# Move the token-input and even-mixer constant loads to the scalar engine's queue, and place the first norm's statistics later

A Trainium2 kernel in raw Bass, reviewed for correctness before it was run.

## The reference

~~~python
import math
import jax, jax.numpy as jnp
from jax import lax
import numpy as np
D_MODEL = 1024
BATCH = 1
SEQ = 512
DEPTH = 2
N_MEM = 256
EPS = 1e-6
POOL_WINDOWS = (2, 4, 8, 16)
POOL_MAX_W = max(POOL_WINDOWS)
POOL_GROUPS = len(POOL_WINDOWS)
POOL_WIDTH = D_MODEL // 2
POOL_GROUP_DIM = POOL_WIDTH // POOL_GROUPS
SGU_WIDTH = D_MODEL // 2
SGU_GROUPS = 4
SGU_GROUP_DIM = SGU_WIDTH // SGU_GROUPS
SGU_CHUNK = 128
EVEN_IN = POOL_WIDTH + 2 * SGU_WIDTH
DIL_HEADS = 8
DIL_HEAD_DIM = 64
DIL_WIDTH = DIL_HEADS * DIL_HEAD_DIM
DIL_PAIRS = ((128, 1), (512, 4), (2048, 16))
DIL_BLOCK = 128
ROPE_THETA = 500000.0
ROPE_DIM = DIL_HEAD_DIM // 4
RET_HEADS = 4
RET_HEAD_DIM = 128
RET_WIDTH = RET_HEADS * RET_HEAD_DIM
RET_CHUNK = 128
RET_THETA = 10000.0
ODD_SIZES = (DIL_WIDTH, DIL_WIDTH, DIL_WIDTH, RET_WIDTH, RET_WIDTH, RET_WIDTH, RET_WIDTH)
ODD_IN = sum(ODD_SIZES)
XATTN_HEADS = 4
XATTN_HEAD_DIM = D_MODEL // XATTN_HEADS
D_FF = -(-8 * D_MODEL // (3 * 256)) * 256
N_EVEN = (DEPTH + 1) // 2
N_ODD = DEPTH // 2
kernel_name = "hybrid_pool_sgu_dilated_retention_block"
def rmsnorm(x, g):
    xf = x.astype(jnp.float32)
    y = xf * lax.rsqrt(jnp.mean(xf * xf, axis=-1, keepdims=True) + EPS)
    return (y * g.astype(jnp.float32)).astype(x.dtype)
def rotary(x, pos, rot_dim, theta):
    half = rot_dim // 2
    inv = 1.0 / jnp.power(jnp.float32(theta), jnp.arange(half, dtype=jnp.float32) / half)
    ang = pos.astype(jnp.float32)[:, None] * inv[None, :]
    cos = jnp.cos(ang)[None, :, None, :]
    sin = jnp.sin(ang)[None, :, None, :]
    xr = x[..., :rot_dim].astype(jnp.float32)
    x1, x2 = xr[..., :half], xr[..., half:]
    rot = jnp.concatenate([x1 * cos - x2 * sin, x1 * sin + x2 * cos], axis=-1).astype(x.dtype)
    return jnp.concatenate([rot, x[..., rot_dim:]], axis=-1)
def pool_mixer(a, w, scale):
    B, S, _ = a.shape
    ag = a.reshape(B, S, POOL_GROUPS, POOL_GROUP_DIM).astype(jnp.float32)
    cs = jnp.pad(jnp.cumsum(ag, axis=1), ((0, 0), (POOL_MAX_W, 0), (0, 0), (0, 0)))
    t = jnp.arange(S)
    outs = []
    for g, win in enumerate(POOL_WINDOWS):
        csg = cs[:, :, g]
        wsum = csg[:, POOL_MAX_W:] - csg[:, POOL_MAX_W - win:POOL_MAX_W - win + S]
        cnt = jnp.minimum(t + 1, win).astype(jnp.float32)[None, :, None]
        outs.append(wsum / cnt - ag[:, :, g])
    d = jnp.stack(outs, axis=2).astype(a.dtype)
    y = jnp.einsum('bsgc,gcd->bsgd', d, w)
    return y.reshape(B, S, POOL_WIDTH) * scale
def sgu_mixer(u, v, norm_g, w_s, b_s):
    B, S, _ = u.shape
    n = S // SGU_CHUNK
    vc = rmsnorm(v, norm_g).reshape(B, n, SGU_CHUNK, SGU_GROUPS, SGU_GROUP_DIM)
    causal = jnp.tril(jnp.ones((SGU_CHUNK, SGU_CHUNK), dtype=bool))
    ws = jnp.where(causal[None], w_s, jnp.zeros_like(w_s))
    mixed = jnp.einsum('gts,bnsgc->bntgc', ws, vc) + jnp.transpose(b_s)[None, None, :, :, None]
    return u * mixed.reshape(B, S, SGU_WIDTH)
def even_mixer(h, w_in, pool_w, pool_scale, sgu_norm, sgu_w, sgu_b, w_out):
    z = h @ w_in
    a = z[..., :POOL_WIDTH]
    uv = jax.nn.gelu(z[..., POOL_WIDTH:])
    u, v = uv[..., :SGU_WIDTH], uv[..., SGU_WIDTH:]
    ya = pool_mixer(a, pool_w, pool_scale)
    yb = sgu_mixer(u, v, sgu_norm, sgu_w, sgu_b)
    return jnp.concatenate([ya, yb], axis=-1) @ w_out
def dilated_branch(q, k, v, dil, steps):
    B, S, H, dh = q.shape
    L = -(-S // dil)
    L = -(-L // DIL_BLOCK) * DIL_BLOCK
    nb = L // DIL_BLOCK
    S_pad = L * dil
    pad = ((0, 0), (0, S_pad - S), (0, 0), (0, 0))
    def sub(t):
        t = jnp.pad(t, pad).reshape(B, L, dil, H, dh)
        return jnp.moveaxis(t, 2, 1).reshape(B, dil, nb, DIL_BLOCK, H, dh)
    def with_prev(t):
        prev = jnp.pad(t, ((0, 0), (0, 0), (1, 0), (0, 0), (0, 0), (0, 0)))[:, :, :-1]
        return jnp.concatenate([prev, t], axis=3)
    qs = sub(q)
    kk = with_prev(sub(k))
    vv = with_prev(sub(v))
    scores = jnp.einsum('brnqhd,brnkhd->brnhqk', qs, kk).astype(jnp.float32) * (dh ** -0.5)
    qi = jnp.arange(DIL_BLOCK)[:, None] + DIL_BLOCK
    ki = jnp.arange(2 * DIL_BLOCK)[None, :]
    dist = qi - ki
    band = (dist >= 0) & (dist <= steps)
    has_prev = (jnp.arange(nb) > 0)[:, None, None]
    mask = band[None] & (has_prev | (ki >= DIL_BLOCK)[None])
    scores = jnp.where(mask[None, None, :, None], scores, -jnp.inf)
    m = jnp.max(scores, axis=-1, keepdims=True)
    p = jnp.exp(scores - m)
    s = jnp.sum(p, axis=-1)
    o = jnp.einsum('brnhqk,brnkhd->brnqhd', p, vv.astype(jnp.float32))
    o = o / jnp.swapaxes(s, 3, 4)[..., None]
    lse = jnp.swapaxes(m[..., 0] + jnp.log(s), 3, 4)
    def unsub(t):
        t = t.reshape((B, dil, L) + t.shape[4:])
        t = jnp.moveaxis(t, 1, 2)
        return t.reshape((B, S_pad) + t.shape[3:])[:, :S]
    return unsub(o), unsub(lse)
def dilated_mixture(q, k, v, pos):
    q = rotary(q, pos, ROPE_DIM, ROPE_THETA)
    k = rotary(k, pos, ROPE_DIM, ROPE_THETA)
    outs, lses = [], []
    for window, dil in DIL_PAIRS:
        o, lse = dilated_branch(q, k, v, dil, window // dil)
        outs.append(o)
        lses.append(lse)
    wts = jax.nn.softmax(jnp.stack(lses, axis=0), axis=0)
    return jnp.einsum('gbsh,gbshd->bshd', wts, jnp.stack(outs, axis=0))
def retention(q, k, v, pos):
    B, S, H, dk = q.shape
    dv = v.shape[-1]
    C = RET_CHUNK
    n = S // C
    q = rotary(q, pos, dk, RET_THETA).astype(jnp.float32)
    k = rotary(k, pos, dk, RET_THETA).astype(jnp.float32) * (dk ** -0.5)
    v = v.astype(jnp.float32)
    gamma = 1.0 - jnp.power(2.0, -5.0 - jnp.arange(H, dtype=jnp.float32))
    log_g = jnp.log(gamma)
    qc = q.reshape(B, n, C, H, dk)
    kc = k.reshape(B, n, C, H, dk)
    vc = v.reshape(B, n, C, H, dv)
    idx = jnp.arange(C, dtype=jnp.float32)
    rel = idx[:, None] - idx[None, :]
    decay = jnp.where(rel[None] >= 0, jnp.exp(jnp.maximum(rel, 0.0)[None] * log_g[:, None, None]), 0.0)
    inner = jnp.einsum('bnihd,bnjhd->bnhij', qc, kc) * decay[None, None]
    y_inner = jnp.einsum('bnhij,bnjhe->bnihe', inner, vc)
    k_decay = jnp.exp((C - 1 - idx)[None, :] * log_g[:, None])
    q_decay = jnp.exp((idx + 1)[None, :] * log_g[:, None])
    chunk_kv = jnp.einsum('bnjhd,hj,bnjhe->bnhde', kc, k_decay, vc)
    g_chunk = jnp.exp(C * log_g)[None, :, None, None]
    def step(state, kv):
        return state * g_chunk + kv, state
    init = jnp.zeros((B, H, dk, dv), jnp.float32)
    _, prev = lax.scan(step, init, jnp.moveaxis(chunk_kv, 1, 0))
    prev = jnp.moveaxis(prev, 0, 1)
    y_cross = jnp.einsum('bnihd,bnhde,hi->bnihe', qc, prev, q_decay)
    y = (y_inner + y_cross).reshape(B, S, H, dv)
    mu = jnp.mean(y, axis=-1, keepdims=True)
    var = jnp.mean(jnp.square(y - mu), axis=-1, keepdims=True)
    return (y - mu) * lax.rsqrt(var + EPS)
def odd_mixer(h, pos, w_in, w_out):
    B, S, _ = h.shape
    z = h @ w_in
    cuts = [int(c) for c in np.cumsum(ODD_SIZES)[:-1]]
    cq, ck, cv, rq, rk, rv, rg = jnp.split(z, cuts, axis=-1)
    dshape = (B, S, DIL_HEADS, DIL_HEAD_DIM)
    rshape = (B, S, RET_HEADS, RET_HEAD_DIM)
    yc = dilated_mixture(cq.reshape(dshape), ck.reshape(dshape), cv.reshape(dshape), pos)
    yc = yc.reshape(B, S, DIL_WIDTH).astype(h.dtype)
    yr = retention(rq.reshape(rshape), rk.reshape(rshape), rv.reshape(rshape), pos)
    yd = jax.nn.silu(rg) * yr.reshape(B, S, RET_WIDTH).astype(h.dtype)
    return jnp.concatenate([yc, yd], axis=-1) @ w_out
def memory_cross_attention(h, mem_n, wq, wkv, wo):
    B, S, _ = h.shape
    M = mem_n.shape[1]
    q = (h @ wq).reshape(B, S, XATTN_HEADS, XATTN_HEAD_DIM)
    kv = (mem_n @ wkv).reshape(B, M, 2, XATTN_HEADS, XATTN_HEAD_DIM)
    k, v = kv[:, :, 0], kv[:, :, 1]
    s = jnp.einsum('bqhd,bkhd->bhqk', q, k).astype(jnp.float32) * (XATTN_HEAD_DIM ** -0.5)
    p = jax.nn.softmax(s, axis=-1).astype(v.dtype)
    o = jnp.einsum('bhqk,bkhd->bqhd', p, v).reshape(B, S, D_MODEL)
    return o @ wo
def swiglu(h, w_gate_up, w_down):
    gu = h @ w_gate_up
    g, u = gu[..., :D_FF], gu[..., D_FF:]
    return (jax.nn.silu(g) * u) @ w_down
def setup_inputs(seed: int = 0) -> dict:
    key = jax.random.key(seed)
    ks = iter(jax.random.split(key, 32))
    f32 = jnp.float32
    def normal(shape, fan_in):
        return jax.random.normal(next(ks), shape, f32) * (fan_in ** -0.5)
    def gain(shape):
        return 1.0 + 0.02 * jax.random.normal(next(ks), shape, f32)
    return {
        "x": jax.random.normal(next(ks), (BATCH, SEQ, D_MODEL), f32),
        "mem": jax.random.normal(next(ks), (BATCH, N_MEM, D_MODEL), f32),
        "even_mix_norm": gain((N_EVEN, D_MODEL)),
        "even_w_in": normal((N_EVEN, D_MODEL, EVEN_IN), D_MODEL),
        "pool_w": normal((N_EVEN, POOL_GROUPS, POOL_GROUP_DIM, POOL_GROUP_DIM), POOL_GROUP_DIM),
        "pool_scale": gain((N_EVEN, POOL_WIDTH)),
        "sgu_norm": gain((N_EVEN, SGU_WIDTH)),
        "sgu_w": normal((N_EVEN, SGU_GROUPS, SGU_CHUNK, SGU_CHUNK), SGU_CHUNK),
        "sgu_b": gain((N_EVEN, SGU_GROUPS, SGU_CHUNK)),
        "even_w_out": normal((N_EVEN, POOL_WIDTH + SGU_WIDTH, D_MODEL), POOL_WIDTH + SGU_WIDTH),
        "odd_mix_norm": gain((N_ODD, D_MODEL)),
        "odd_w_in": normal((N_ODD, D_MODEL, ODD_IN), D_MODEL),
        "odd_w_out": normal((N_ODD, DIL_WIDTH + RET_WIDTH, D_MODEL), DIL_WIDTH + RET_WIDTH),
        "xattn_norm": gain((DEPTH, D_MODEL)),
        "mem_norm": gain((DEPTH, D_MODEL)),
        "xattn_wq": normal((DEPTH, D_MODEL, D_MODEL), D_MODEL),
        "xattn_wkv": normal((DEPTH, D_MODEL, 2 * D_MODEL), D_MODEL),
        "xattn_wo": normal((DEPTH, D_MODEL, D_MODEL), D_MODEL),
        "ffn_norm": gain((DEPTH, D_MODEL)),
        "ffn_w_gate_up": normal((DEPTH, D_MODEL, 2 * D_FF), D_MODEL),
        "ffn_w_down": normal((DEPTH, D_FF, D_MODEL), D_FF),
        "final_norm": gain((D_MODEL,)),
    }
def reference(x, mem, even_mix_norm, even_w_in, pool_w, pool_scale, sgu_norm, sgu_w, sgu_b,
              even_w_out, odd_mix_norm, odd_w_in, odd_w_out, xattn_norm, mem_norm, xattn_wq,
              xattn_wkv, xattn_wo, ffn_norm, ffn_w_gate_up, ffn_w_down, final_norm):
    pos = jnp.arange(x.shape[1], dtype=jnp.int32)
    h = x
    for layer in range(DEPTH):
        i = layer // 2
        if layer % 2 == 0:
            h = h + even_mixer(rmsnorm(h, even_mix_norm[i]), even_w_in[i], pool_w[i], pool_scale[i],
                               sgu_norm[i], sgu_w[i], sgu_b[i], even_w_out[i])
        else:
            h = h + odd_mixer(rmsnorm(h, odd_mix_norm[i]), pos, odd_w_in[i], odd_w_out[i])
        h = h + memory_cross_attention(rmsnorm(h, xattn_norm[layer]), rmsnorm(mem, mem_norm[layer]),
                                       xattn_wq[layer], xattn_wkv[layer], xattn_wo[layer])
        h = h + swiglu(rmsnorm(h, ffn_norm[layer]), ffn_w_gate_up[layer], ffn_w_down[layer])
    return rmsnorm(h, final_norm)
_drawn_inputs = setup_inputs
def setup_inputs(seed=0):
    import zlib
    import numpy as np
    out = dict(_drawn_inputs(seed))
    spreads = {}
    factors = {'even_mix_norm': 3.057,
     'pool_scale': 4.463,
     'sgu_norm': 8.0,
     'sgu_b': 6.559,
     'odd_mix_norm': 4.555,
     'xattn_norm': 8.0,
     'mem_norm': 8.0,
     'ffn_norm': 3.24,
     'final_norm': 2.754}
    for name, (base, spread) in spreads.items():
        noise = np.random.default_rng([zlib.crc32(name.encode()), seed]).standard_normal(out[name].shape)
        drawn = base * np.exp(spread * noise) if base else spread * noise
        out[name] = __import__('jax').numpy.asarray(drawn.astype(out[name].dtype))
    for name, factor in factors.items():
        out[name] = (out[name] * factor).astype(out[name].dtype)
    return out
~~~

## The kernel before

This version passed the check below.

Parts that the change does not touch are left out, as marked.

~~~python
from contextlib import ExitStack
import numpy as np
import concourse.bass as bass
from concourse import mybir
F32 = mybir.dt.float32
F32R = mybir.dt.float32r
ACT = mybir.ActivationFunctionType
ALU = mybir.AluOpType
AX = mybir.AxisListType
P = 128
D = 1024
S = 512
M = 256
KT = D // P
TT = S // P
MT = M // P
DFF = 2816
FT = DFF // P
EPS = 1e-6
LAYERS = 2
RING = 4
LEAD = 3
UW = 1024
WINDOWS = (2, 4, 8, 16)
PAD = 16
DIL_H, RET_H, X_H = 8, 4, 4
DH = 64
NEG = -1e30
U_V, U_A, U_OUT0, U_MIX0 = 0, 4, 12, 20
U_DV, U_DQK, U_RV, U_RQK, U_RG, U_OUT1, U_MIX1 = 0, 4, 12, 16, 24, 28, 36
U_KV = 2 * KT
U_X = 2 * KT
F_DN, F_END = 2 * FT, 2 * FT + 3 * KT
KV_UNIT = (0, U_KV + U_MIX0 + U_X + F_END + U_MIX1)
MIX_UNIT = (U_KV, KV_UNIT[1] - U_MIX1)
X_UNIT = (U_KV + U_MIX0, KV_UNIT[1] + U_KV)
F_UNIT = tuple(u + U_X for u in X_UNIT)
UNITS = F_UNIT[1] + F_END
A_V, A_A, A_U, A_POOL, A_SGU, A_OUT0, A_MIX0 = 0, 4, 8, 12, 16, 20, 28
B_V, B_QK, B_RV, B_D, B_R, B_OUT1, B_MIX1 = 0, 4, 12, 16, 32, 36, 44
A_K, A_XV, A_KV = 0, 8, 12
A_Q, A_XO, A_O, A_X = 0, 8, 16, 24
A_DN, A_F = 2 * FT, 2 * FT + KT
KV_ACC = (0, A_KV + A_MIX0 + A_X + A_F + B_MIX1)
MIX_ACC = (A_KV, KV_ACC[1] - B_MIX1)
X_ACC = (A_KV + A_MIX0, KV_ACC[1] + A_KV)
F_ACC = tuple(a + A_X for a in X_ACC)
C_EVEN, C_ODD, C_XN, C_FN, C_MN, C_PS, C_ALL = 0, 8, 16, 32, 48, 64, 68
X_ORDER = (("xs", 0), ("xs", 1), ("xt", 0), ("xs", 2), ("xt", 1), ("xs", 3), ("xt", 2), ("xt", 3))
# ... lines 50 to 92 left out
BLOCK = {0: (0, 512), 1: (512, 384), 3: (896, 128), 2: (1024, 256)}
ROWS = {0: (0, 128), 1: (128, 256), 2: (384, 384), 3: (768, 512)}
def program(nc, d):
    who, aux_at = aux_plan()
    with ExitStack() as ctx:
        def sem(name):
            return ctx.enter_context(nc.semaphore(name))
        def fixed(name, shape, dt=F32):
            return ctx.enter_context(nc.sbuf_tensor(name, shape, dt))
# ... lines 102 to 108 left out
        y_lo = at("y_lo", 16, [P, KT, S], F32R)
        x_tok = at("x_tok", 0, [P, TT, D])
        mem_tok = at("mem_tok", 56, [P, MT, D])
        wsum = at("wsum", 8, [P, 3, PAD + S])
        a_pad = at("a_pad", 23.75, [P, 4, PAD + S])
        vn = at("vn", 32, [P, TT, S])
        uu = at("uu", 40, [P, 4, S])
        ws_t = at("ws_t", 80, [P, 4, P])
        pool_w = at("pool_w", 82, [P, 4, P])
        sgu_b = at("sgu_b", 84, [P, 4, P])
        sgu_g = at("sgu_g", 86, [P, S])
        mem_hi = at("mem_hi", 32, [P, KT, M], F32R)
        mem_lo = at("mem_lo", 40, [P, KT, M], F32R)
# ... lines 122 to 153 left out
        diag = tmp[:, 3, :]
        junk = tmp[:, 0:2, :].rearrange("p a b -> p (a b)")
        fin_g = memT[:, 0:KT // 2, :].rearrange("p a b -> p (a b)")
        sqsum = fixed("sqsum", [P, S])
# ... lines 158 to 161 left out
        vecs = fixed("vecs", [P, C_ALL])
        invcnt = fixed("invcnt", [P, 4, PAD])
        mean_w = fixed("mean_w", [P, 1])
        mexp = fixed("mexp", [P, TT])
        ssq = fixed("ssq", [P, TT])
        ssq_m = fixed("ssq_m", [P, MT])
        ssq_v = fixed("ssq_v", [P, TT])
# ... lines 169 to 181 left out
        accs = [ctx.enter_context(nc.psum_tensor(f"acc{i}", [P, 512], F32)) for i in range(4)]
        auxs = [ctx.enter_context(nc.psum_tensor(f"aux{i}", [P, 512], F32)) for i in range(4)]
# ... lines 184 to 194 left out
        vecs_in = sem("vecs_in")
        x_in = sem("x_in")
        c0_in = sem("c0_in")
        c1_in = sem("c1_in")
        c2_in = sem("c2_in")
        fin_in = sem("fin_in")
        const_set = sem("const_set")
        ws_masked = sem("ws_masked")
        x_sq = sem("x_sq")
        sq_ready = sem("sq_ready")
        sq_added = sem("sq_added")
# ... lines 206 to 224 left out
        d_ready = sem("d_ready")
        silu_ready = sem("silu_ready")
        prod_ready = sem("prod_ready")
        ahi_ready = sem("ahi_ready")
        act_ready = sem("act_ready")
        shifted = sem("shifted")
        rot_half = sem("rot_half")
        rot_ready = sem("rot_ready")
        dve_step = sem("dve_step")
        max_ready = sem("max_ready")
        exp_ready = sem("exp_ready")
        p_ready = sem("p_ready")
        pt_ready = sem("pt_ready")
        in_ready = sem("in_ready")
        rvar_ready = sem("rvar_ready")
        rrstd_ready = sem("rrstd_ready")
        y_full = sem("y_full")
        y_ready = sem("y_ready")
        out_ready_v = sem("out_ready_v")
        out_ready_a = sem("out_ready_a")
        out_in = sem("out_in")
        def lin(c, i, k):
            return c if i is None else i * k + c
        def aux_free(eng, t):
            if t >= 4:
                w = who[t - 4]
                eng.wait_ge(aux_free_v if w == "v" else aux_free_a, who[:t - 3].count(w))
        def slot_free(eng, n, i=None):
            ends, count = used[n]
            eng.wait_ge(acc_done if ends else unit_used, lin(count, i, RING))
        PHX, PHM1 = (8, 24), 16
        XMAX, DMAX = (0, 2 * X_H + TT * DIL_H), 2 * X_H
        SILU = (0, FT + RET_H)
        ROUND = {0: 1, 1: 3, 2: 4, 3: 5, 4: 6, 5: 7, 6: 8}
        def kv_split_due(n):
            return {**{j + 1: (j,) for j in range(KT)}, 12: (8, 9), 16: (10, 11)}.get(n, ())
        def kv_tile(j, k, v):
            if j < KT:
                return k[:, j, :]
            c, m = (j - KT) // MT, (j - KT) % MT
            return v[:, m, c * S:(c + 1) * S]
        def freed_v(t):
            return who[:t + 1].count("v")
        def freed_a(t):
            return who[:t + 1].count("a")
        def decay(h):
            return decay012[:, h, :] if h < 3 else sqsum[:, :]
        used, mid = [], [0]
        def rows_used(t, tiles, per=1):
            for j in range(tiles):
                for e in range(per):
                    mid[0] += e < per - 1
                    used.append((e == per - 1, t + j + 1 if e == per - 1 else mid[0]))
        def cols_used(t, tiles):
            for q in range(4):
                mid[0] += q < 3
                used.append((q == 3, t + tiles if q == 3 else mid[0]))
        def kv_used(a):
            rows_used(a + A_K, KT)
            cols_used(a + A_XV, MT)
            cols_used(a + A_XV + MT, MT)
        for layer in range(LAYERS):
            a = MIX_ACC[layer]
            if layer == 0:
                kv_used(KV_ACC[0])
                cols_used(a + A_V, TT)
                rows_used(a + A_A, 8)
                rows_used(a + A_OUT0, KT)
            else:
                cols_used(a + B_V, TT)
                rows_used(a + B_QK, 8)
                cols_used(a + B_RV, TT)
                for h in range(DIL_H):
                    for r in side_units(h):
                        if r is not None:
                            used.append((True, a + B_D + r[1] + 1))
                rows_used(a + B_OUT1, KT)
                kv_used(KV_ACC[1])
            rows_used(X_ACC[layer] + A_Q, KT)
            rows_used(X_ACC[layer] + A_O, KT)
            rows_used(F_ACC[layer], 2 * FT)
            rows_used(F_ACC[layer] + A_DN, KT, 3)
        assert len(used) == UNITS
        mem_rows = d["mem"].rearrange("a (t p) n -> p (a t) n", p=P)
        block = ctx.enter_context(nc.Block())
        @block.sync
        def _(sp):
            for q in (0, 2):
                sp.dma_start(mem_tok[:, :, q * 256:(q + 1) * 256], mem_rows[:, :, q * 256:(q + 1) * 256])\
                    .then_inc(mem_in[q], 16)
            for j in range(RING):
                if j == 1:
                    for q in range(4):
                        sp.wait_ge(mem_in[q], 16)
                sp.dma_start(raw[:, j, :], d["weights"][j]).then_inc(raw_in[j], 16)
            for t in range(TT):
                sp.dma_start(x_tok[:, t, :], d["x"][0, t * P:(t + 1) * P, :]).then_inc(x_in, 16)
            sp.dma_start(sgu_g[:, :], d["sgu_g"]).then_inc(c0_in, 16)
            sp.dma_start(sgu_b[:, :, :], d["sgu_b"].rearrange("p (g t) -> p g t", g=4)).then_inc(c0_in, 16)
            sp.dma_start(ws_t[:, :, :], d["ws_t"]).then_inc(c0_in, 16)
            sp.dma_start(pool_w[:, :, :], d["pool_w"]).then_inc(c0_in, 16)
            sp.dma_start(invcnt[:, :, :], d["invcnt"].rearrange("p (g t) -> p g t", g=4)).then_inc(c0_in, 16)
            with sp.Fori(1, UNITS // RING) as i:
                for j in range(RING):
                    sp.wait_ge(lo_ready, i * RING + (j - RING + 1))
                    sp.dma_start(raw[:, j, :], d["weights"][bass.ds(i * RING + j, 1)].rearrange("a p n -> p (a n)"))\
                        .then_inc(raw_in[j], 16)
            for t in range(TT):
                sp.wait_ge(out_ready_a if t % 2 else out_ready_v, t // 2 + 1)
                sp.dma_start(d["out"][0, t * P:(t + 1) * P, :], y_tok[:, t, :]).then_inc(out_in, 16)
            sp.wait_ge(out_in, 16 * TT)
        @block.scalar
        def _(act):
            def split(n, i=None):
                if n >= UNITS:
                    return
                s = n % RING
                act.wait_ge(raw_in[s], lin(16 * (n // RING + 1), i, 16))
                if n >= RING:
                    slot_free(act, n - RING, i)
                act.activation(w_hi[:, s, :], raw[:, s, :], ACT.Copy).then_inc(hi_ready, 1)
            def residual(norm, j, gcol, t):
                act.wait_ge(acc_drained, t + 1)
                dst = sqsum[:, :] if j == 0 else tmp[:, j % 2, :]
                if j >= 3:
                    act.wait_ge(sq_added, 6 * (norm - 1) + j - 2)
                act.activation(dst, hT[:, j, :], ACT.Square).then_inc(sq_ready, 1)
                if gcol is not None:
                    act.activation(u_hi[:, j, :], hT[:, j, :], ACT.Copy, scale=vecs[:, gcol + j:gcol + j + 1])\
                        .then_inc(uhi_ready, 1)
            def mem_hi_part(layer, j):
                act.wait_ge(aux_free_v, freed_v(aux_at["mem"] + j // 2))
                act.activation(mem_hi[:, j, :], memT[:, j, :], ACT.Copy,
                               scale=vecs[:, C_MN + 8 * layer + j:C_MN + 8 * layer + j + 1]).then_inc(mhi_ready, 1)
            def kv_hi_parts(layer, n):
                for j in kv_split_due(n):
                    act.wait_ge(acc_drained, KV_ACC[layer] + j + 1)
                    act.activation(kv_tile(j, xk_hi, xv_hi), kv_tile(j, xk, xv), ACT.Copy).then_inc(kvhi_ready, 1)
            def y_hi_part(j, src, scale=1.0):
                act.activation(y_hi[:, j, :], src, ACT.Copy, scale=scale).then_inc(part_hi, 1)
            act.dma_start(ident[:, :], d["ident"]).then_inc(ident_in, 16)
            act.dma_start(vecs[:, :], d["vecs"]).then_inc(vecs_in, 16)
            for q in (1, 3):
                act.dma_start(mem_tok[:, :, q * 256:(q + 1) * 256], mem_rows[:, :, q * 256:(q + 1) * 256])\
                    .then_inc(mem_in[q], 16)
            act.wait_ge(vecs_in, 16)
            for j in range(KT):
                if j == 2:
                    split(0)
                mem_hi_part(0, j)
            for n in range(1, LEAD):
                split(n)
            for t in range(MT):
                if t:
                    act.wait_ge(x_sq, t)
                act.activation(junk, mem_tok[:, t, :], ACT.Square, accum_out=ssq_m[:, t:t + 1]).then_inc(x_sq, 1)
            for j in range(KT):
                split(j + LEAD)
                kv_hi_parts(0, j)
                if 2 <= j < 2 + TT:
                    act.wait_ge(x_in, 16 * TT)
                    act.wait_ge(x_sq, MT + j - 2)
                    act.activation(junk, x_tok[:, j - 2, :], ACT.Square, accum_out=ssq[:, j - 2:j - 1])\
                        .then_inc(x_sq, 1)
            for j in range(KT):
                split(KT + j + LEAD)
                kv_hi_parts(0, KT + j)
                t = aux_at["x"] + j
                act.wait_ge(aux_done, t + 1)
                act.activation(hT[:, j, :], auxs[t % 4][:, :], ACT.Copy).then_inc(aux_free_a, 1)
                act.wait_ge(aux_free_a, freed_a(t))
                act.activation(u_hi[:, j, :], hT[:, j, :], ACT.Copy, scale=vecs[:, C_EVEN + j:C_EVEN + j + 1])\
                    .then_inc(uhi_ready, 1)
            kv_hi_parts(0, U_KV)
            a0, u0 = MIX_ACC[0], MIX_UNIT[0]
            for n in range(4):
                split(u0 + n + LEAD)
            for t in range(TT):
                act.wait_ge(acc_drained, a0 + A_V + t + 1)
                act.activation(vn[:, t, :], vn[:, t, :], ACT.Gelu_apprx_tanh).then_inc(vgelu, 1)
                act.wait_ge(vgelu, t + 1)
                if t == 0:
                    act.wait_ge(x_sq, TT + MT)
                else:
                    act.wait_ge(vsq, t)
                act.activation(junk[:, 0:S], vn[:, t, :], ACT.Square, accum_out=ssq_v[:, t:t + 1]).then_inc(vsq, 1)
                split(u0 + t + 4 + LEAD)
            for g in range(4):
                split(u0 + g + 8 + LEAD)
                act.wait_ge(acc_drained, a0 + A_U + g + 1)
                act.activation(uu[:, g, :], uu[:, g, :], ACT.Gelu_apprx_tanh).then_inc(ugelu, 1)
            for g in range(4):
                act.wait_ge(acc_done, a0 + A_POOL + g + 1)
                y_hi_part(g, accs[(a0 + A_POOL + g) % 4][:, :], scale=vecs[:, C_PS + g:C_PS + g + 1])
            for g in range(4):
                act.wait_ge(y_full, g + 1)
                y_hi_part(4 + g, tmp[:, g % 2, :])
            def out_phase(layer, norm, u0, a0, gcol, with_mem=False):
                for j in range(KT):
                    split(u0 + j + LEAD)
                    residual(norm, j, gcol, a0 + j)
                    if with_mem and j < KT // 2:
                        mem_hi_part(layer, 2 * j)
                        mem_hi_part(layer, 2 * j + 1)
            def cross_attention(layer):
                a0, u0 = X_ACC[layer], X_UNIT[layer]
                def exps(h):
                    for q in range(TT):
                        act.wait_ge(max_ready, XMAX[layer] + 2 * h + q // 2 + 1)
                        t = aux_at["xs", layer, h] + q // 2
                        ins = act.activation(xp[:, h % 2, q, :], auxs[t % 4][:, (q % 2) * M:(q % 2 + 1) * M], ACT.Exp,
                                             bias=nmax[:, h % 2, q:q + 1], accum_out=psums[:, h % 2, q:q + 1])
                        if q % 2:
                            ins.then_inc(aux_free_a, 1)
                def turned(h):
                    for k in range(MT):
                        t = aux_at["xt", layer, h] + k
                        act.wait_ge(aux_done, t + 1)
                        act.activation(xpt_hi[:, h % 2, k, :], auxs[t % 4][:, :], ACT.Copy).then_inc(pthi_ready, 1)
                def parts(h):
                    for e in range(2):
                        t = a0 + A_XO + 2 * h + e
                        act.wait_ge(acc_done, t + 1)
                        y_hi_part(2 * h + e, accs[t % 4][:, :])
                def q_hi_part(j):
                    act.wait_ge(acc_drained, a0 + A_Q + j + 1)
                    act.activation(y_hi[:, j, :], xq[:, j, :], ACT.Copy).then_inc(qhi_ready, 1)
                for j in range(KT):
                    if j >= 2:
                        q_hi_part(j - 1)
                    split(u0 + j + LEAD)
                    if j == 1:
                        q_hi_part(0)
                    if j == 6:
                        turned(0)
                    elif j >= 3 and j % 2:
                        exps(j // 2 - 1)
                q_hi_part(KT - 1)
                turned(1)
                exps(3)
                parts(0)
                turned(2)
                parts(1)
                turned(3)
                parts(2)
                parts(3)
                out_phase(layer, 3 * layer + 2, u0 + KT, a0 + A_O, C_FN + 8 * layer)
            def ffn(layer):
                u0, a0 = F_UNIT[layer], F_ACC[layer]
                pr0 = layer * FT
                if layer == LAYERS - 1:
                    act.dma_start(fin_g, d["final_g"]).then_inc(fin_in, 16)
                def group(g, i=None):
                    for e in range(2):
                        pair = 2 * g + e
                        n = u0 + 4 * g + 2 * e
                        if g or e:
                            act.wait_ge(prod_ready, lin(pr0 + pair, i, 2))
                        split(n + LEAD, i)
                        if g or e:
# ... lines 485 to 503 left out
            def odd_mixer():
# ... lines 505 to 517 left out
                def exps(h):
                    for i in range(TT):
                        act.wait_ge(max_ready, DMAX + 4 * h + i + 1)
                        o, w = ROWS[i]
                        act.activation(dp[:, h % 2, o:o + w], dp[:, h % 2, o:o + w], ACT.Exp,
                                       bias=nmax[:, h % 2, i:i + 1], accum_out=psums[:, h % 2, i:i + 1])\
                            .then_inc(exp_ready, 1)
                def turned(h):
# ... lines 526 to 582 left out
        def _(pool):
# ... lines 584 to 603 left out
            power(rstd_tok[:, :], var_e[:, :], TT)
            pool.wait_ge(c0_in, 16 * 5)
            pool.affine_select(out=ws_t[:, :, :], in_=ws_t[:, :, :], compare_op=ALU.is_ge, fill=0.0, base=0,
                               pattern=[[0, 4], [1, P]], channel_multiplier=-1).then_inc(ws_masked, 1)
            steps = 0
# ... lines 609 to 650 left out
        def _(dve):
# ... lines 652 to 684 left out
                for t in range(TT):
                    ins = dve.tensor_scalar(diag[:, t * P:(t + 1) * P], ident[:, :], rstd_tok[:, t:t + 1], None,
                                            ALU.mult)
                ins.then_inc(diag_ready, 1)
            def make_row(norm):
                t = aux_at["row", norm]
                dve.wait_ge(aux_done, t + 1)
                dve.tensor_copy(rstd_row[:, :], auxs[t % 4][:, :]).then_inc(aux_free_v, 1)
                dve.wait_ge(aux_free_v, freed_v(t))
            def scaled(t, dst, sems=None, f=None):
                dve.wait_ge(acc_done, t + 1)
                if f is None:
                    ins = dve.tensor_tensor(dst, acc(t)[:, :], rstd_row[:, :], ALU.mult)
                else:
                    ins = dve.scalar_tensor_tensor(out=dst, in0=acc(t)[:, :], scalar=f, in1=rstd_row[:, :],
                                                   op0=ALU.mult, op1=ALU.mult)
                ins.then_inc(acc_drained, 1)
            def scaled_tok(t, dst, i):
                dve.wait_ge(acc_done, t + 1)
                dve.tensor_scalar(dst, acc(t)[:, :], rstd_tok[:, i:i + 1], None, ALU.mult).then_inc(acc_drained, 1)
            def mem_lo_part(layer, j):
                c = C_MN + 8 * layer + j
                dve.wait_ge(mhi_ready, 8 * layer + j + 1)
                dve.scalar_tensor_tensor(out=mem_lo[:, j, :], in0=memT[:, j, :], scalar=vecs[:, c:c + 1],
                                         in1=mem_hi[:, j, :].bitcast(F32), op0=ALU.mult, op1=ALU.subtract)\
                    .then_inc(mlo_ready, 1)
            def out_tile(j):
                k = aux_at["out"] + j
                if j == 0:
                    dve.wait_ge(fin_in, 16)
                w = slice(j * P, (j + 1) * P)
                dve.wait_ge(aux_done, k + 1)
                dve.tensor_tensor(y_tok[:, :, w], auxs[k % 4][:, :].rearrange("p (t f) -> p t f", t=TT),
                                  fin_g[:, w].rearrange("p (a f) -> p a f", a=1).broadcast_to([P, TT, P]),
                                  ALU.mult).then_inc(aux_free_v, 1)
            def residual_phase(layer, norm, a0, u0, per, gcol, with_mem=False):
                for j in range(KT):
                    for e in range(per):
                        split(u0 + per * j + e + LEAD)
                    dve.wait_ge(acc_done, a0 + j + 1)
                    dve.tensor_tensor(hT[:, j, :], hT[:, j, :], acc(a0 + j)[:, :], ALU.add).then_inc(acc_drained, 1)
                    if gcol is not None and j:
                        u_lo_part(norm, j - 1, gcol)
                    if norm == 6 and j:
                        out_tile(j - 1)
                    if with_mem and j < KT // 2:
                        mem_lo_part(layer, 2 * j)
                        mem_lo_part(layer, 2 * j + 1)
                if gcol is not None:
                    u_lo_part(norm, KT - 1, gcol)
            def kv_drain(layer, j):
                t = KV_ACC[layer] + j
                dve.wait_ge(acc_done, t + 1)
                if j < KT:
                    ins = dve.tensor_tensor(kv_tile(j, xk, xv), acc(t)[:, 0:M], rstd_mrow[:, :], ALU.mult)
                else:
                    m = (j - KT) % MT
                    ins = dve.tensor_scalar(kv_tile(j, xk, xv), acc(t)[:, :], rstd_m[:, m:m + 1], None, ALU.mult)
                ins.then_inc(acc_drained, 1)
            def kv_lo_parts(layer, n):
                for j in kv_split_due(n):
                    dve.wait_ge(kvhi_ready, A_KV * layer + j + 1)
                    dve.tensor_tensor(kv_tile(j, xk_lo, xv_lo), kv_tile(j, xk, xv),
                                      kv_tile(j, xk_hi, xv_hi).bitcast(F32), ALU.subtract).then_inc(kvlo_ready, 1)
            for t in range(4):
                k = aux_at["mem"] + t
                dve.wait_ge(aux_done, k + 1)
                dve.tensor_copy(memT[:, 2 * t:2 * t + 2, :], auxs[k % 4][:, :].rearrange("p (a b) -> p a b", a=2))\
                    .then_inc(aux_free_v, 1)
                if t == 2:
                    split(0)
            dve.wait_ge(aux_free_v, freed_v(aux_at["mem"] + 3))
            for j in range(KT):
                mem_lo_part(0, j)
            for n in range(1, LEAD):
                split(n)
            dve.wait_ge(x_sq, MT)
            dve.tensor_scalar(var_m[:, :], ssq_m[:, :], 1.0 / D, EPS, ALU.mult, ALU.add).then_inc(var_ready, 1)
            for j in range(KT):
                split(j + LEAD)
                if j == 0:
                    dve.wait_ge(rstd_ready, 1)
                    for t in range(MT):
                        ins = dve.tensor_scalar(diag[:, t * P:(t + 1) * P], ident[:, :], rstd_m[:, t:t + 1], None,
                                                ALU.mult)
                    ins.then_inc(diag_ready, 1)
                if j == 1:
                    t = aux_at["mem row"]
                    dve.wait_ge(aux_done, t + 1)
                    dve.tensor_copy(rstd_mrow[:, :], auxs[t % 4][:, 0:M]).then_inc(aux_free_v, 1)
                    dve.wait_ge(aux_free_v, freed_v(t))
                    kv_drain(0, 0)
                if j:
                    kv_drain(0, j)
                kv_lo_parts(0, j)
                if j == 6:
                    dve.wait_ge(x_sq, MT + TT)
                    dve.tensor_scalar(var_e[:, 0:TT], ssq[:, 0:TT], 1.0 / D, EPS, ALU.mult, ALU.add)\
                        .then_inc(var_ready, 1)
                    make_diag(0)
            for j in range(KT):
                split(KT + j + LEAD)
                kv_lo_parts(0, KT + j)
                if j:
                    u_lo_part(0, j - 1, C_EVEN)
                if j % 4 == 3:
                    for m in range(MT):
                        kv_drain(0, KT + (j // 4) * MT + m)
            u_lo_part(0, KT - 1, C_EVEN)
            kv_lo_parts(0, U_KV)
            a0, u0 = MIX_ACC[0], MIX_UNIT[0]
            for n in range(4):
                split(u0 + n + LEAD)
                if n == 0:
                    make_row(0)
            for t in range(TT):
                scaled_tok(a0 + A_V + t, vn[:, t, :], t)
            def pooled(g):
                win = WINDOWS[g]
                dve.wait_ge(win_ready, g + 1)
                n1 = step(dve.tensor_tensor(tmp[:, 2, 0:PAD], wsum[:, 2, PAD:2 * PAD], invcnt[:, g, :], ALU.mult))
                dve.scalar_tensor_tensor(out=a_pad[:, g, 2 * PAD:PAD + S], in0=wsum[:, 2, 2 * PAD:PAD + S], scalar=1.0 / win,
                                         in1=a_pad[:, g, 2 * PAD:PAD + S], op0=ALU.mult, op1=ALU.subtract)
                dve.wait_ge(dve_step, n1)
                dve.tensor_tensor(a_pad[:, g, PAD:2 * PAD], tmp[:, 2, 0:PAD], a_pad[:, g, PAD:2 * PAD], ALU.subtract)\
                    .then_inc(d_ready, 1)
            dve.wait_ge(const_set, 4)
            dve.wait_ge(c0_in, 16 * 5)
            for g in range(4):
                split(u0 + 4 + g + LEAD)
                scaled(a0 + A_A + g, a_pad[:, g, PAD:PAD + S])
                if g == 0:
                    dve.wait_ge(vsq, TT)
                    dve.tensor_scalar(var_v[:, :], ssq_v[:, :], 1.0 / S, EPS, ALU.mult, ALU.add)\
                        .then_inc(var_ready, 1)
                if g == 1:
                    dve.wait_ge(rstd_ready, 3)
                    for t in range(TT):
                        dve.scalar_tensor_tensor(out=vn[:, t, :], in0=vn[:, t, :], scalar=rstd_v[:, t:t + 1],
                                                 in1=sgu_g[:, :], op0=ALU.mult, op1=ALU.mult).then_inc(vn_ready, 1)
            for g in range(4):
                split(u0 + 8 + g + LEAD)
                scaled(a0 + A_U + g, uu[:, g, :])
                pooled(g)
            for g in range(4):
                t = a0 + A_POOL + g
                y_lo_part(g, acc(t)[:, :], g + 1, acc_drained, scale=vecs[:, C_PS + g:C_PS + g + 1])
            for g in range(4):
                t = a0 + A_SGU + g
                dve.wait_ge(acc_done, t + 1)
                if g >= 2:
                    dve.wait_ge(y_ready, g - 1)
                dve.tensor_tensor(tmp[:, g % 2, :].rearrange("p (n t) -> p n t", n=TT),
                                  acc(t)[:, :].rearrange("p (n t) -> p n t", n=TT),
                                  sgu_b[:, g:g + 1, :].broadcast_to([P, TT, P]), ALU.add).then_inc(acc_drained, 1)
                dve.wait_ge(acc_drained, t + 1)
                dve.wait_ge(ugelu, g + 1)
                dve.tensor_tensor(tmp[:, g % 2, :], tmp[:, g % 2, :], uu[:, g, :], ALU.mult).then_inc(y_full, 1)
                if g:
                    y_lo_part(4 + g - 1, tmp[:, (g - 1) % 2, :], 4 + g, y_ready)
            y_lo_part(7, tmp[:, 1, :], 8, y_ready)
            residual_phase(0, 1, a0 + A_OUT0, u0 + U_OUT0, 1, C_XN)
            def cross_attention(layer):
                norm = 3 * layer + 1
                a0, u0 = X_ACC[layer], X_UNIT[layer]
                if layer:
                    for j in range(KT):
                        split(KV_UNIT[1] + j + LEAD)
                        kv_drain(1, j)
                        kv_lo_parts(1, j)
                        if j == 2:
                            mean_to_var(norm)
                            make_diag(norm)
                        if j == 4:
                            make_row(norm)
                    for j in range(KT):
                        split(KV_UNIT[1] + KT + j + LEAD)
                        kv_lo_parts(1, KT + j)
                        if j % 4 == 3:
                            for m in range(MT):
                                kv_drain(1, KT + (j // 4) * MT + m)
                    kv_lo_parts(1, U_KV)
                def q_lo_part(j):
                    dve.wait_ge(qhi_ready, KT * layer + j + 1)
                    dve.tensor_tensor(y_lo[:, j, :], xq[:, j, :], y_hi[:, j, :].bitcast(F32), ALU.subtract)\
                        .then_inc(qlo_ready, 1)
                def turned(h):
                    for k in range(MT):
                        t = aux_at["xt", layer, h] + k
                        dve.wait_ge(pthi_ready, MT * (X_H * layer + h) + k + 1)
                        dve.tensor_tensor(xpt_lo[:, h % 2, k, :], auxs[t % 4][:, :],
                                          xpt_hi[:, h % 2, k, :].bitcast(F32), ALU.subtract).then_inc(aux_free_v, 1)
                def maxima(h):
                    for q in range(2):
                        t = aux_at["xs", layer, h] + q
                        dve.wait_ge(aux_done, t + 1)
                        dve.tensor_reduce(nmax[:, h % 2, 2 * q:2 * q + 2],
                                          auxs[t % 4][:, :].rearrange("p (a b) -> p a b", a=2), AX.X, ALU.max,
# ... lines 883 to 1107 left out
        def _(pe):
# ... lines 1109 to 1198 left out
            def turn_x(j):
                t = aux_at["x"] + j
                aux_free(pe, t)
                for i in range(TT):
                    ins = pe.transpose(auxs[t % 4][:, i * P:(i + 1) * P], x_tok[:, i, j * P:(j + 1) * P], ident[:, :])
                ins.then_inc(aux_done, 1)
            a0, u0 = KV_ACC[0], KV_UNIT[0]
            for j in range(KT):
                rows_unit(u0 + j, a0 + A_K + j, mem_hi, mem_lo,
                          before=(lambda k: pe.wait_ge(mlo_ready, k + 1)) if j == 0 else None)
                if j == 1:
# ... lines 1210 to 1213 left out
                    pe.matmul(auxs[t % 4][:, 0:M], ones[:, :], diag[:, 0:M], start=True, stop=True)\
                        .then_inc(aux_done, 1)
            pe.wait_ge(x_in, 16 * TT)
            for j in range(4):
                turn_x(j)
# ... lines 1219 to 1226 left out
            for g in range(4):
                t = a0 + A_POOL + g
                acc_free(t)
                pe.wait_ge(d_ready, g + 1)
                pe.matmul(accs[t % 4][:, :], pool_w[:, g, :], a_pad[:, g, PAD:PAD + S], start=True, stop=True)\
                    .then_inc(acc_done, 1)
            pe.wait_ge(vn_ready, TT)
            pe.wait_ge(ws_masked, 1)
            for g in range(4):
                t = a0 + A_SGU + g
                acc_free(t)
                for n in range(TT):
                    ins = pe.matmul(accs[t % 4][:, n * P:(n + 1) * P], vn[:, n, g * P:(g + 1) * P], ws_t[:, g, :],
                                    start=True, stop=True)
                ins.then_inc(acc_done, 1)
# ... lines 1242 to 1455 left out
DIL_ORDER = np.concatenate([np.arange(0, 8), np.arange(16, 40), np.arange(8, 16), np.arange(40, DH)])
def constants():
# ... lines 1458 to 1467 left out
    return {
# ... lines 1469 to 1472 left out
        "decay": np.ascontiguousarray(decay),
        "invcnt": np.ascontiguousarray(np.broadcast_to(inv.reshape(1, -1), (P, 4 * PAD))),
    }
def weight_units(w):
# ... lines 1477 to 1515 left out
def kernel(**inputs):
# ... lines 1517 to 1525 left out
    arrays["vecs"] = np.ascontiguousarray(np.concatenate(
        [columns(w[k]) for k in ("even_mix_norm", "odd_mix_norm", "xattn_norm", "ffn_norm", "mem_norm", "pool_scale")],
        axis=1))
    arrays["ws_t"] = np.ascontiguousarray(w["sgu_w"][0].transpose(2, 0, 1))
    arrays["pool_w"] = np.ascontiguousarray(w["pool_w"][0].transpose(1, 0, 2))
    arrays["sgu_b"] = np.ascontiguousarray(np.broadcast_to(w["sgu_b"][0].reshape(1, -1), (P, 4 * P)))
    arrays["sgu_g"] = np.ascontiguousarray(np.broadcast_to(w["sgu_norm"][0][None], (P, S)))
    arrays["final_g"] = np.ascontiguousarray(np.broadcast_to(w["final_norm"][None], (P, D)))
    nc = bacc.Bacc("TRN2", target_bir_lowering=False, num_devices=1)
    named = {f"in_{k}": a for k, a in arrays.items()}
    d = {k: nc.dram_tensor(f"in_{k}", a.shape, F32, kind="ExternalInput").ap() for k, a in arrays.items()}
    d["out"] = nc.dram_tensor("out_h", (1, S, D), F32, kind="ExternalOutput").ap()
# ... lines 1538 to 1541 left out
~~~

## The change

The sync queue should carry nothing but the weight stream between the memory tokens and the output stores, so that the weight units after the first four are not held up behind 2 MiB of `x` and the even mixer's constants. The scalar engine now issues the four `x_tok` loads after it has squared the memory tokens, and the five `c0_in` loads after the K projection loop. Because `x` arrives later, its sums of squares move to the last four trips of the scalar engine's K loop. The vector engine's variance and diagonal move to trips 1 and 3 of the V loop.

~~~diff
--- before.py
+++ after.py
@@ -316,15 +316,8 @@
                 if j == 1:
                     for q in range(4):
                         sp.wait_ge(mem_in[q], 16)
                 sp.dma_start(raw[:, j, :], d["weights"][j]).then_inc(raw_in[j], 16)
-            for t in range(TT):
-                sp.dma_start(x_tok[:, t, :], d["x"][0, t * P:(t + 1) * P, :]).then_inc(x_in, 16)
-            sp.dma_start(sgu_g[:, :], d["sgu_g"]).then_inc(c0_in, 16)
-            sp.dma_start(sgu_b[:, :, :], d["sgu_b"].rearrange("p (g t) -> p g t", g=4)).then_inc(c0_in, 16)
-            sp.dma_start(ws_t[:, :, :], d["ws_t"]).then_inc(c0_in, 16)
-            sp.dma_start(pool_w[:, :, :], d["pool_w"]).then_inc(c0_in, 16)
-            sp.dma_start(invcnt[:, :, :], d["invcnt"].rearrange("p (g t) -> p g t", g=4)).then_inc(c0_in, 16)
             with sp.Fori(1, UNITS // RING) as i:
                 for j in range(RING):
                     sp.wait_ge(lo_ready, i * RING + (j - RING + 1))
                     sp.dma_start(raw[:, j, :], d["weights"][bass.ds(i * RING + j, 1)].rearrange("a p n -> p (a n)"))\
@@ -377,16 +370,23 @@
             for t in range(MT):
                 if t:
                     act.wait_ge(x_sq, t)
                 act.activation(junk, mem_tok[:, t, :], ACT.Square, accum_out=ssq_m[:, t:t + 1]).then_inc(x_sq, 1)
+            for t in range(TT):
+                act.dma_start(x_tok[:, t, :], d["x"][0, t * P:(t + 1) * P, :]).then_inc(x_in, 16)
             for j in range(KT):
                 split(j + LEAD)
                 kv_hi_parts(0, j)
-                if 2 <= j < 2 + TT:
+                if KT - TT <= j:
                     act.wait_ge(x_in, 16 * TT)
-                    act.wait_ge(x_sq, MT + j - 2)
-                    act.activation(junk, x_tok[:, j - 2, :], ACT.Square, accum_out=ssq[:, j - 2:j - 1])\
+                    act.wait_ge(x_sq, MT + j - (KT - TT))
+                    act.activation(junk, x_tok[:, j - (KT - TT), :], ACT.Square, accum_out=ssq[:, j - (KT - TT):j - (KT - TT) + 1])\
                         .then_inc(x_sq, 1)
+            act.dma_start(sgu_g[:, :], d["sgu_g"]).then_inc(c0_in, 16)
+            act.dma_start(sgu_b[:, :, :], d["sgu_b"].rearrange("p (g t) -> p g t", g=4)).then_inc(c0_in, 16)
+            act.dma_start(ws_t[:, :, :], d["ws_t"]).then_inc(c0_in, 16)
+            act.dma_start(pool_w[:, :, :], d["pool_w"]).then_inc(c0_in, 16)
+            act.dma_start(invcnt[:, :, :], d["invcnt"].rearrange("p (g t) -> p g t", g=4)).then_inc(c0_in, 16)
             for j in range(KT):
                 split(KT + j + LEAD)
                 kv_hi_parts(0, KT + j)
                 t = aux_at["x"] + j
@@ -776,16 +776,17 @@
                     kv_drain(0, 0)
                 if j:
                     kv_drain(0, j)
                 kv_lo_parts(0, j)
-                if j == 6:
+            for j in range(KT):
+                split(KT + j + LEAD)
+                kv_lo_parts(0, KT + j)
+                if j == 1:
                     dve.wait_ge(x_sq, MT + TT)
                     dve.tensor_scalar(var_e[:, 0:TT], ssq[:, 0:TT], 1.0 / D, EPS, ALU.mult, ALU.add)\
                         .then_inc(var_ready, 1)
+                if j == 3:
                     make_diag(0)
-            for j in range(KT):
-                split(KT + j + LEAD)
-                kv_lo_parts(0, KT + j)
                 if j:
                     u_lo_part(0, j - 1, C_EVEN)
                 if j % 4 == 3:
                     for m in range(MT):
~~~

## The check

The check is the build for the chip, then a run in the instruction-level simulator with its race detector on. The run must end, and the outputs must be finite and agree with the reference within bounds. The ways it can end:

A. it passes
B. a data race: two accesses to the same memory (SBUF, PSUM or DRAM) that nothing orders, a PSUM bank conflict among them
C. a semaphore race: a wait that different increments can meet, or an increment or clear that is not ordered with a wait and can change what the wait sees
D. deadlock or hang: instructions wait on each other for ever, whether the build finds the cycle, the simulator stops, or the run times out
E. NaN or inf turns up in an output or on the way
F. wrong values: finite, but they differ from the reference by more than the check allows
G. a read of memory that was never written or still holds another tile's data, or an access out of bounds
H. the build refuses the kernel: no space, an operand or instruction that the hardware rules do not allow, or a check of the builder such as low-precision accumulation
I. the chip stops the program with an error

## The review, before the run

The change alters no arithmetic. The risks are a wait cycle from the moved statistics, a count that no longer matches, and an aliased region now written at a later time.

**Counts.** `x_in` still gets 4 × 16 = 64, and the visible waits are for `16 * TT`. `c0_in` gets 5 × 16 = 80, and the visible waits are for `16 * 5`. Each semaphore is waited on only at its full total and is fed by one queue, so no partial count can satisfy a wait. `x_sq` gets MT = 2 plus 4. The squares run at j = 4..7 with waits `MT + j - (KT - TT)` = 2..5, and the accumulator columns are `ssq[:, 0:1]` to `ssq[:, 3:4]`. The DVE wait for `MT + TT` = 6 is reachable. `var_ready` keeps its order: memory, tokens, then v.

**Deadlock, scalar side.** At j = 4 ACT waits on `x_in`, whose DMAs it issued before the loop with no wait of their own. ACT's `kv_hi_parts` in this loop needs only `acc_drained` up to 7, from DVE drains in the K loop. DVE's K loop itself no longer waits for `x_sq`, since the j == 6 wait has left that loop.

**Deadlock, vector side (least trusted).** `make_diag(0)` now sits at j == 3 of the V loop. Before it, DVE needs `split(KT + 3 + LEAD)`, unit 14, whose slot needs unit 10 = KT + 2 used. It also needs `uhi_ready` for `u_lo_part(0, 1)`. `kv_lo_parts(0, 11)` has nothing due.

The PE row matmul that needs this diagonal is not shown, but the aux plan bounds its place. `aux_at["x"]` covers eight consecutive tiles. If the row came before them, one of the first four `turn_x` calls would need a bank freed by `make_row(0)`. That runs after the V loop, so the old version would have hung. The row therefore follows `turn_x(7)`.

`turn_x(7)` needs x tile 3 freed by ACT at j = 3 of its V loop. ACT reaches that only after its own split of unit 14, so PE has already run unit KT + 2. DVE's remaining needs are met at that point, and no cycle closes.

**Pool.** `power(rstd_tok...)` waits for the token variance, and afterwards Pool waits for `c0_in`. ACT issues those loads after its K loop, with no dependence on Pool's mask. `make_diag` needs only the power, which comes before the `c0_in` wait.

**Diagonal reuse.** `diag` is `tmp[:, 3, :]`. DVE waits for `aux_done` of the memory row at j == 1 of the K loop before this second write, so PE has finished reading the first diagonal. `junk` is `tmp[:, 0:2, :]`; its next ACT use is guarded by `act.wait_ge(x_sq, TT + MT)`.

**Aliased memory.** `x_tok` covers 0–16 KiB, and `wsum` (from 8 KiB) lies over it. The old loads ran with no guard beyond the memory loads, so nothing else could touch that range between then and the last x read. The new load falls inside that interval.

The same argument covers `ws_t`, `pool_w`, `sgu_b` and `sgu_g` at 80–88 KiB, and `invcnt` is a fixed tensor. The `wsum` writers are partly hidden, but they had to be ordered after PE's x reads already, and those reads keep their place.

**Readers of the moved loads.** ACT and PE wait on `x_in` before touching `x_tok`. DVE waits on `c0_in` before `invcnt`, `sgu_g` and `sgu_b`. PE reads `pool_w` after `d_ready`, which follows DVE's wait. PE reads `ws_t` after `ws_masked`, which follows Pool's wait.

**Lost ordering.** DVE no longer waits for all of ACT's squares at the end of the K loop. The drains, splits and low parts there have their own waits and touch neither `x_tok`, `ssq` nor `junk`.

**Build and numerics.** The DMAs are plain same-dtype copies, and ACT already issues such copies. Shapes are unchanged, and so is the operand order of every sum.

Chances: A 93%, B 2%, C 0.5%, D 2.5%, E 0.3%, F 0.7%, G 0.5%, H 0.4%, I 0.1%.

Forecast: A

## The result

The version passed the check.

## Which parts matter

Each of these was run through the same check:

- the change without its part at lines 320 to 326 (from `for t in range(TT):`) of the kernel before: failed with a data race ("RaceCondition: Single-core race (core 0) / WRITE(x_tok_53) without proper synchronization with prior op WRITE(x_tok_53) that updates x_in to 16, but this WRITE only waited on x_in >= 0. Both are SDMA packets (numbered per (queue, engine) ring, over the whole run, in the order their producers registered them): prior is packets on HWDGE queue of SP (qSPDynamicHW) engines 0,1,2,3,4,5,6,7,8,9,10,11,12,13,14,15 (#6 on engine 0); current is packets on HWDGE queue of Activation (qActDynamicHW) engines 0,1,2,3,4,5,6,7,8,9,10,11,12,13,14,15 (#4 on engine 0): diff")
- the change without its part at lines 381 to 381 (from `for j in range(KT):`) of the kernel before: deadlocked ("DeadlockException: Deadlock detected! / simulate(): machine quiescent with 19 timeline(s) still parked — deadlock: /   core 0 I-1611: parked on SemWait { wait: SyncWait { sync_type: semaphore, id: 130, ant_name: Some("var_ready"), wait_mode: sem_ge_imm, wait_value: Some(2), wait_reg: None }, receive_overhead_ns: 35 }")
- the change without its part at lines 384 to 389 (from `if 2 <= j < 2 + TT:`) of the kernel before: deadlocked ("DeadlockException: Deadlock detected! / simulate(): machine quiescent with 6 timeline(s) still parked — deadlock: /   core 0 I-1612: parked on SemWait { wait: SyncWait { sync_type: semaphore, id: 119, ant_name: Some("c0_in"), wait_mode: sem_ge_imm, wait_value: Some(80), wait_reg: None }, receive_overhead_ns: 35 }")

## Why

The change moves two groups of loads to another queue and moves the squares of `x`, with the variance and diagonal made from them, later. The passing run shows that it meets the check. The part-left-out runs show that three of its four parts have to be made together.

**One writer per buffer.** In the lines shown, `x_tok` is now loaded only by `act.dma_start(x_tok[:, t, :], ...)`. With the sync-queue loads left in, the simulator reported `WRITE(x_tok_53) without proper synchronization with prior op WRITE(x_tok_53)`.

Its packet numbers fit the first load of each loop if numbering starts at 0 with one number per DMA. SP has two memory loads and four weight loads ahead of it (#6). ACT has `ident`, `vecs` and two memory loads ahead (#4). The nine duplicated loads would also raise `x_in` to 128 and `c0_in` to 160, so waits for 64 and 80 would no longer mean that one full set had landed.

**Every wait still has a producer.** Without the scalar-queue `x` loads, nothing raises `x_in`:
- ACT stops at `act.wait_ge(x_in, 16 * TT)` on trip j = 4, before its first token square.
- `x_sq` therefore stays at MT = 2, and DVE's later `dve.wait_ge(x_sq, MT + TT)` needs 6.
- The second increment of `var_ready` follows that wait, and the tool named a timeline parked on `var_ready` with value 2.

This is a missing producer, not a cycle. The run without the part that holds the `c0_in` loads is the same: a timeline stays parked on `c0_in` at 80, because no line issues the five loads. That run also put the squares back on trips 2 to 5, so it does not say what moving the squares alone does.

**Full totals only.** Four loads share `x_in` and five share `c0_in`. The Trainium skill's page "DMA: Bandwidth & Descriptors" says that an intermediate count does not tell which bytes have landed. The waits printed are for `16 * TT` and `16 * 5`, the whole totals.

**The squares.** On trips j = 4..7 the waits `MT + j - (KT - TT)` are 2..5, and the columns of `ssq` are 0..3. Keeping the old slice `j - 2:j - 1` would give columns 2..5 of a tensor with four (not run).

**The vector engine's wait.** On ACT's trip j = 7, `kv_hi_parts(0, 7)` comes before the last square and needs `acc_drained` at 7. That value comes from `kv_drain(0, 6)` on DVE's trip 6 of the K loop.

By count, then, a DVE wait for all six squares on trip 5 or earlier would close a cycle. DVE's wait would stand before `kv_drain(0, 6)`, and ACT's last square would stand behind a wait for that drain (not run).

The old place, trip 6 after the drain, would by the same count only stall (not run). The new place, trip 1 of the V loop, lies past every drain the squares need.

**The diagonal.** `make_diag(0)` on trip 3 of the V loop still precedes `make_row(0)`, which comes after that loop. The earlier use of `diag` is closed by DVE's wait on the memory row's `aux_done` at j == 1 of the K loop.

**Not settled.** The DVE part left out by itself is not run. PE's place for the token row matmul and the `wsum` writers are in lines left out, so their ordering rests on the pass and on the earlier version's pass. No timing is shown, so whether the move helps the weight stream is open.

## On a chip

No chip run is shown, and no timing is reported with the pass. The skill page "DMA: Bandwidth & Descriptors" says that DMAs from the sync and scalar queues run on the same 16 engines and interleave, so a second issuing queue adds no bandwidth; whether the later issue of these loads helps the weight stream is not measured. The code's waits for the full 64 and 80 do not depend on the order in which the loads finish.

## The review in hindsight

The review was right. The deciding steps were the counts and the producer check: "Each semaphore is waited on only at its full total and is fed by one queue" and "ACT waits on `x_in`, whose DMAs it issued before the loop". The part-left-out runs fail exactly where those statements stop being true: two queues writing `x_tok`, no producer for `x_in`, no producer for `c0_in`.

The argument that the token row's aux tile follows `turn_x(7)` used the earlier version's pass well, since the PE lines are left out.

One step could have gone further. The review noted that ACT needs `acc_drained` "up to 7" in the K loop and that DVE no longer waits there, but did not count how near the old place was. `kv_drain(0, 6)` supplies the 7 on DVE's trip 6, so a wait one trip earlier would have closed a cycle by that count (not run). Working it out would have shown that, by count, keeping the old place would be a stall and not a deadlock, and how much margin the new place adds.

## What to carry to other kernels

When a load moves to another queue, check that the old issue is gone and that the new one exists: here a leftover copy was a write race, and a missing one left waits parked for ever. Recount each completion semaphore that several loads in flight together share to its full total, since a lower value then does not tell which bytes have landed. When a producer moves later in one engine's loop, list the waits in front of it and place the consumer's wait after whatever satisfies them.
